# A change to a kernel

A Trainium2 kernel in raw Bass for eight cores. Each change is traced through the code before it is run; then its result is given, and at the end why.

## The inputs

From the reference program:

~~~python
D_MODEL = 2048
BATCH = 8
SEQ = 2048
DEPTH = 1
N_META = 16
POOL_WIDTH = D_MODEL // 2
POOL_WINDOWS = (2, 4, 8, 16)
N_POOL_GROUPS = len(POOL_WINDOWS)
POOL_GROUP_DIM = POOL_WIDTH // N_POOL_GROUPS
CONV_WIDTH = D_MODEL // 2
CONV_KERNEL = 31
D_FF = 4 * D_MODEL
IN_COLS = POOL_WIDTH + 2 * CONV_WIDTH + 2 * D_MODEL
RMS_EPS = 1e-6
LN_EPS = 1e-5
def setup_inputs(seed: int = 0) -> dict:
    key = jax.random.key(seed)
    ks = jax.random.split(key, 24)
    f32 = jnp.float32
    n = lambda k, shape, s: jax.random.normal(k, shape, f32) * s
    gain = lambda k, shape: 1.0 + 0.05 * jax.random.normal(k, shape, f32)
    return {
        "x": jax.random.normal(ks[0], (BATCH, SEQ, D_MODEL), f32),
        "meta": n(ks[1], (N_META, D_MODEL), 1.0),
        "g_pre_mix": gain(ks[2], (DEPTH, D_MODEL)),
        "w_in": n(ks[3], (DEPTH, D_MODEL, IN_COLS), D_MODEL ** -0.5),
        "w_pool_grp": n(ks[4], (DEPTH, N_POOL_GROUPS, POOL_GROUP_DIM, POOL_GROUP_DIM), POOL_GROUP_DIM ** -0.5),
        "pool_scale": gain(ks[5], (DEPTH, POOL_WIDTH)),
        "w_pool_out": n(ks[6], (DEPTH, POOL_WIDTH, D_MODEL), POOL_WIDTH ** -0.5),
        "w_dw": n(ks[7], (DEPTH, CONV_KERNEL, CONV_WIDTH), CONV_KERNEL ** -0.5),
        "b_dw": n(ks[8], (DEPTH, CONV_WIDTH), 0.02),
        "conv_ln_g": gain(ks[9], (DEPTH, CONV_WIDTH)),
        "conv_ln_b": n(ks[10], (DEPTH, CONV_WIDTH), 0.02),
        "w_conv_out": n(ks[11], (DEPTH, CONV_WIDTH, D_MODEL), CONV_WIDTH ** -0.5),
        "w_o": n(ks[12], (DEPTH, D_MODEL, D_MODEL), D_MODEL ** -0.5),
        "g_post_mix": gain(ks[13], (DEPTH, D_MODEL)),
        "g_pre_mlp": gain(ks[14], (DEPTH, D_MODEL)),
        "w_up": n(ks[15], (DEPTH, D_MODEL, D_FF), D_MODEL ** -0.5),
        "w_down": n(ks[16], (DEPTH, D_FF, D_MODEL), D_FF ** -0.5),
        "g_post_mlp": gain(ks[17], (DEPTH, D_MODEL)),
    }
~~~

## The kernel

This version passes the check below. Parts that the changes do not touch are left out, as marked.

~~~python
import contextlib
import numpy as np
import concourse.bass as bass
import concourse.mybir as mybir
from concourse.bass_utils import run_bass_kernel_spmd
F32 = mybir.dt.float32
BF16 = mybir.dt.bfloat16
AF = mybir.ActivationFunctionType
ALU = mybir.AluOpType
AX = mybir.AxisListType
D = 2048
SEQ = 2048
NMETA = 16
CW = 1024
KCONV = 31
TP = 1024
NPASS = SEQ // TP
RMS_EPS = 1e-6
# ... lines 19 to 30 left out
    def up(self, sem, *step):
        n = self.now.get(sem, 0) + 1
        self.now[sem] = n
        assert self.value.setdefault((sem,) + step, n) == n, (sem, step)
        return 1
    def at(self, sem, *step):
        if self.strict:
            return self.value[(sem,) + step]
        return self.value.get((sem,) + step, 1)
class Dry:
    def then_inc(self, sem, n):
        return self
    def wait_ge(self, sem, n):
        return self
# ... lines 45 to 48 left out
def build_program():
    nc = bass.Bass("TRN2", target_bir_lowering=False, dynamic_dma_scratch_size=DMA_SCRATCH)
    def din(name, shape):
        return nc.dram_tensor(name, list(shape), F32, kind="ExternalInput").ap()
    x_d = din("x", [16, 128, SEQ])
# ... lines 54 to 63 left out
    h_d = nc.dram_tensor("h_keep", [16, 128, SEQ], F32, kind="Internal").ap()
# ... lines 65 to 72 left out
        at = ptr[0]
# ... lines 74 to 76 left out
    wdw = cst[:, 0:248]
    gpm, gpl, gqm, gql = (cst[:, 248 + 16 * i:264 + 16 * i] for i in range(4))
    psc, bdw, lng, lnb = (cst[:, 312 + 8 * i:320 + 8 * i] for i in range(4))
# ... lines 80 to 83 left out
    wgrp = sb(room(4096), [128, 4, 2, 256], BF16, "wgrp")
# ... lines 85 to 93 left out
    U = sb(U0, [128, 2, 16, 512], BF16, "u")
    F = sb(F0, [128, 2, 16, 512], F32, "f")
# ... lines 96 to 98 left out
    hid = sb(H0, [128, 16, TP], BF16, "hid")
    cc = sb(H0, [128, 8, TP], F32, "cc")
    pB = [[sb(H0 + 4096 * j + 2048 * h, [128, 512], BF16, f"pB{j}_{h}") for j in range(8)] for h in range(2)]
    hsq = sb(H0, [128, 8, 512], F32, "hsq")
    vst = sb(H0 + 16384, [128, 2, TP], F32, "vst")
    sgst = sb(H0 + 24576, [128, 2, TP], F32, "sgst")
    aa = sb(A0, [128, 8, 1056], BF16, "aa")
    pA = sb(P0, [128, 8, TP], BF16, "pA")
    def piece(i, name):
        return sb(S0 + 2048 * i, [128, 512], F32, name)
# ... lines 109 to 120 left out
    i_r = [r_o, piece(7, "ri1")]
    xsq0 = [accY, accH]
    metaT = sb(S0 + 2048, [128, 16, 16], F32, "metaT")
    msq = sb(S0 + 3072, [128, 16, 16], F32, "msq")
# ... lines 125 to 127 left out
    mss = sb(S0 + 1536, [128, 16], F32, "mss")
    mrt = sb(S0 + 1600, [128, 16], F32, "mrt")
# ... lines 130 to 140 stand in the diff
    users = [[] for _ in range(8)]
    def add_tile(name, src, slot):
        i = len(tiles)
        tile_no[name] = i
        tiles.append(src)
# ... lines 146 to 150 left out
    for s in range(NPASS):
        ahead = [((kind, s, t), w_in_d[IN_AT[kind] + t]) for kind, t in FRONT]
# ... lines 153 to 157 left out
        for i, (name, src) in enumerate(ahead):
# ... lines 159 to 163 left out
        for i, (name, src) in enumerate(back):
# ... lines 165 to 169 left out
    def cols(s, h):
        return slice(s * TP + h * 512, s * TP + h * 512 + 512)
# ... lines 172 to 175 left out
    LAST = NPASS - 1
    T = Counts()
    BK = {}
    with contextlib.ExitStack() as es:
        def semaphore(name):
            return es.enter_context(nc.semaphore("s_" + name))
        mm_done, act_done, dve_done = semaphore("mm_done"), semaphore("act_done"), semaphore("dve_done")
        tile_in = [semaphore(f"tile{i}") for i in range(8)]
        x0_in = [semaphore(f"x0_{i}") for i in range(8)]
        x1_in = [semaphore(f"x1_{i}") for i in range(4)]
# ... lines 186 to 191 stand in the diff
        cst_in, meta_in, wgrp_in = (semaphore(n) for n in ("cst_in", "meta_in", "wgrp_in"))
# ... lines 193 to 203 stand in the diff
            def take(i, step, by):
                if freed[i] is not None:
# ... lines 206 to 210 left out
            def next_bank(step, by):
                i = ring[0] % 6
                ring[0] += 1
                return take(i, step, by)
            def arrive(name):
                i = tile_no[name]
                e.wait_ge(tile_in[slot_of[i]], 16 * slot_use[i])
                return slots[slot_of[i]]
            def leave(name):
                T.value[("mm", "tile", tile_no[name])] = T.now["mm"]
            def group(step, by, w, n, c0, nk, rhs, pace=None, cols_n=512):
                bk = next_bank(step, by)
                for k in range(nk):
                    if pace is not None:
                        pace(k)
                    inst = e.matmul(bk[:, 0:cols_n], lhsT=w[:, k * n + c0:k * n + c0 + 128], rhs=rhs(k), start=(k == 0),
                                    stop=(k == nk - 1))
                inst.then_inc(mm_done, T.up("mm", *step))
            def raw_tile(kind, h, w):
# ... lines 230 to 237 stand in the diff
                        if k == 15:
                            inst.then_inc(mm_done, T.up("mm", *steps[oc]))
            def meta_group(kind, j, w, c0, i):
                step = ("m" + kind, j)
                bk = take(6 + i, step, "act")
                for k in range(16):
                    inst = e.matmul(bk[:, 0:16], lhsT=w[:, k * 256 + c0:k * 256 + c0 + 128], rhs=uTm[:, k, :],
                                    start=(k == 0), stop=(k == 15))
                inst.then_inc(mm_done, T.up("mm", *step))
# ... lines 247 to 256 left out
            def in_tile(kind, s, t, w, halves):
                for h in halves:
                    for oc in range(2):
                        group((kind, s, 2 * t + oc, h), "act", w, 256, oc * 128, 16, lambda k: U[:, h, k, :], u_pace(s, h))
            def in_tile_pairs(kind, s, t, w):
                for oc in range(2):
                    for h in range(2):
                        group((kind, s, 2 * t + oc, h), "act", w, 256, oc * 128, 16, lambda k: U[:, h, k, :], u_pace(s, h))
# ... lines 265 to 268 left out
            for s in range(NPASS):
                if s == 0:
# ... lines 271 to 280 left out
                    for (kind, t), w in zip(RAW, held):
                        raw_tile(kind, 1, w)
                        if kind == "g":
                            e.wait_ge(dve_done, T.at("dve", "a0", 1, 15))
                            ones_sum(("N1", 0, 1), accH, "act")
                    e.wait_ge(dve_done, T.at("dve", "uTm"))
                    for (kind, t), w in zip(RAW, held):
# ... lines 288 to 300 stand in the diff
                    leave((kind, s, t))
                    if s > 0 and (kind, t) == ("v", 0):
                        e.wait_ge(dve_done, T.at("dve", "af", s - 1, 1, 15))
# ... lines 304 to 323 stand in the diff
                        e.wait_ge(act_done, T.at("act", "grp", s, 7, 1))
                    for j in (2 * pr, 2 * pr + 1):
                        group(("ya", s, h, j), "dve", w, 512, (j % 4) * 128, 8, lambda k: pA[:, k, h * 512:(h + 1) * 512])
                    if pr % 2 == 1:
                        leave(("po", s, h, pr // 2))
# ... lines 329 to 402 left out
                for g, (h, c0, n) in enumerate(groups(s)):
                    for t in range(8):
# ... lines 405 to 412 left out
                        if t == 0 and g > 0:
                            h0, d0, n0 = groups(s)[g - 1]
# ... lines 415 to 417 left out
            h, c0, n = groups(LAST)[last]
            e.wait_ge(dve_done, T.at("dve", "af", LAST, last, 15))
            ones_sum(("NF", LAST, last), (accY, accH)[h][:, c0:c0 + n], "act", 6, n)
        def scalar(e):
            def root(step, dst, n=512, bias=eps[:, 0:1]):
# ... lines 423 to 448 stand in the diff
                bk = bank_of(kind, s, j, h)
                half = slice(h * 512, (h + 1) * 512)
                if kind == "v":
                    if j >= 2:
                        e.wait_ge(dve_done, T.at("dve", "glu", s, j - 2))
                    e.activation(out=vst[:, j % 2, half], in_=bk, func=AF.Copy).then_inc(
                        act_done, T.up("act", "v", s, j, h))
                elif kind == "g":
                    if j >= 2:
                        e.wait_ge(dve_done, T.at("dve", "glu", s, j - 2))
                    e.activation(out=sgst[:, j % 2, half], in_=bk, func=AF.Sigmoid).then_inc(
                        act_done, T.up("act", "g", s, j, h))
                elif kind == "z":
                    if j >= 4:
                        e.wait_ge(dve_done, T.at("dve", "zkeep", s, j - 4))
                    elif s == 0:
                        e.wait_ge(dve_done, T.at("dve", "u", 0, 0, 15))
                    else:
                        e.wait_ge(out_kept[0], 64 * s)
# ... lines 468 to 477 stand in the diff
                e.wait_ge(mm_done, T.at("mm", "m" + kind, j))
                bk = bank_of("m" + kind, j)
                if kind == "v":
                    e.activation(out=vm[:, j, :], in_=bk[:, 0:16], func=AF.Copy).then_inc(act_done, T.up("act", "mv", j))
                elif kind == "g":
                    e.activation(out=sgm[:, j, :], in_=bk[:, 0:16], func=AF.Sigmoid).then_inc(
                        act_done, T.up("act", "mg", j))
                else:
                    e.activation(out=halo_z[:, j, :], in_=bk[:, 1:16], func=AF.Copy).then_inc(
                        act_done, T.up("act", "mz", j))
# ... lines 488 to 495 left out
            def ln_root(s, h):
                e.wait_ge(dve_done, T.at("dve", "lnq", s, h))
                e.activation(out=acq, in_=acq, func=AF.Sqrt, bias=eps[:, 1:2]).then_inc(act_done, T.up("act", "lnsd", s, h))
            def ln_silu(s, h, j):
                e.wait_ge(dve_done, T.at("dve", "lnscale", s, h, j))
                e.activation(out=pB[h][j], in_=cc[:, j, h * 512:(h + 1) * 512], func=AF.Silu, scale=lng[:, j:j + 1],
                             bias=lnb[:, j:j + 1]).then_inc(act_done, T.up("act", "pB", s, h, j))
            n_hq = 0
            for s in range(NPASS):
                if s == 0:
# ... lines 506 to 509 left out
                            e.activation(out=sgst[:, j, half], in_=sgst[:, j, half], func=AF.Sigmoid).then_inc(
                                act_done, T.up("act", "g", 0, j, h))
# ... lines 512 to 550 stand in the diff
                    if oc == 0:
                        e.wait_ge(dve_done, T.at("dve", "m", s, h, 15))
                    bk = bank_of("y", s, h, oc)
                    e.activation(out=F[:, h, oc, :], in_=bk, func=AF.Copy).then_inc(act_done, T.up("act", "yc", s, h, oc))
                    e.activation(out=bk, in_=bk, func=AF.Square).then_inc(act_done, T.up("act", "yq", s, h, oc))
# ... lines 556 to 567 left out
                def relu(q, jj, h, n):
                    e.wait_ge(mm_done, T.at("mm", "up", s, q, jj, h))
                    if n >= NRS:
                        e.wait_ge(dve_done, T.at("dve", "rs", s, n - NRS))
                    e.activation(out=rs[n % NRS], in_=bank_of("up", s, q, jj, h), func=AF.Relu).then_inc(
                        act_done, T.up("act", "up", s, q, jj, h))
# ... lines 574 to 580 stand in the diff
                    ln_silu(s, 1, j)
                root(("NO", s, 0), r_o)
# ... lines 583 to 615 left out
                for q in range(1, 4):
                    for jj in range(16):
# ... lines 618 to 620 left out
                        if q == 1 and jj == 1:
                            for h in range(2):
                                e.wait_ge(mm_done, T.at("mm", "NH", s, h))
                                e.activation(out=e4[h], in_=bank_of("NH", s, h), func=AF.Square,
                                             scale=4.0 * RMS_EPS ** 0.5 / D, bias=eps[:, 2:3]).then_inc(
                                    act_done, T.up("act", "NH", s, h))
                        if q == 2 and jj == 1 and s + 1 < NPASS:
                            root(("N1", s + 1, 0), n_r[0])
                            root(("N1", s + 1, 1), n_r[1])
# ... lines 630 to 636 stand in the diff
                            e.activation(out=banks[7], in_=rowX[r % 3], func=AF.Square).then_inc(
                                act_done, T.up("act", "q1", s + 1, h, k))
                for g, (h, c0, w) in enumerate(groups(s)):
                    for oc in range(16):
                        part = F[:, h, oc, c0:c0 + w]
# ... lines 642 to 651 left out
            h, c0, w = groups(LAST)[last]
            root(("NF", LAST, last), e4[h][:, c0:c0 + w], w, bias=0.0)
        def vector(e):
            def add(out, a, b, *step):
                return e.tensor_tensor(out=out, in0=a, in1=b, op=ALU.add).then_inc(dve_done, T.up("dve", *step))
# ... lines 657 to 661 left out
            e.memset(eps[:, 0:1], RMS_EPS)
            e.memset(eps[:, 1:2], LN_EPS)
# ... lines 664 to 673 stand in the diff
                acc = xsq0[h]
                e.wait_ge(act_done, T.at("act", "q0", h, k))
                if k > 1:
                    e.wait_ge(dve_done, T.at("dve", "a0", h, k - 1))
                add(acc, acc, hsq[:, (h * 16 + k) % 8, :], "a0", h, k)
            def scaled(h, k):
                if k == 0:
                    e.wait_ge(mm_done, T.at("mm", "z", 0, 1, h))
                e.scalar_tensor_tensor(out=U[:, h, k, :], in0=F[:, h, k, :], scalar=gpm[:, k:k + 1], in1=i_r[h],
                                       op0=ALU.mult, op1=ALU.mult).then_inc(dve_done, T.up("dve", "u", 0, h, k))
            def raw_evict(kind, h):
                half = slice(h * 512, (h + 1) * 512)
# ... lines 686 to 692 stand in the diff
                    e.tensor_tensor(out=out, in0=bank_of(kind, 0, j, h), in1=i_r[h], op=ALU.mult).then_inc(
                        dve_done, T.up("dve", kind, 0, j, h))
# ... lines 695 to 728 stand in the diff
            for k in range(16):
                scaled(1, k)
            raw_evict("z", 1)
            def tail(s, h, k):
                if k < 16:
# ... lines 734 to 743 stand in the diff
                e.wait_ge(act_done, T.at("act", "fg", LAST, g, 4 * i + 3))
                e.tensor_tensor(out=part, in0=part, in1=e4[h][:, c0:c0 + w].unsqueeze(1).broadcast_to([128, 4, w]),
                                op=ALU.mult).then_inc(dve_done, T.up("dve", "fr", LAST, g, i))
                if c0 == 0:
# ... lines 748 to 750 left out
            for s in range(NPASS):
# ... lines 752 to 755 left out
                def glu(j):
# ... lines 757 to 771 left out
                    if s + 1 < NPASS:
                        e.wait_ge(dve_done, T.at("dve", "ahalo", s, j))
                        e.tensor_copy(out=halo_a[:, j, :], in_=aa[:, j, 1024:1054]).then_inc(
                            dve_done, T.up("dve", "akeep", s, j))
                def tap(j, k, c0, n):
# ... lines 777 to 790 stand in the diff
                    for k in range(k0, k1):
# ... lines 792 to 799 stand in the diff
                        e.wait_ge(dve_done, T.at("dve", "z", s, j, 1))
# ... lines 801 to 806 left out
                    src = z
                    for i in range(j // 2 + 1):
# ... lines 809 to 811 left out
                        src = pt[i % 2]
# ... lines 813 to 816 left out
                def sum_c(h, j):
                    half = slice(h * 512, (h + 1) * 512)
                    e.wait_ge(dve_done, T.at("dve", "tap", s, j, h, KCONV - 1))
                    if j > 1:
                        e.wait_ge(dve_done, T.at("dve", "acs", s, h, j - 1))
                    add(acs, cc[:, 0, half] if j == 1 else acs, cc[:, j, half], "acs", s, h, j)
                def sum_q(h, j):
                    e.wait_ge(act_done, T.at("act", "csq", s, h, j))
                    if j > 1:
                        e.wait_ge(dve_done, T.at("dve", "acq", s, h, j - 1))
                    add(acq, acq, csq[j % 2], "acq", s, h, j)
# ... lines 828 to 890 left out
                def square_hid(q, jj, h, n):
                    e.wait_ge(act_done, T.at("act", "up", s, q, jj, h))
                    e.tensor_tensor(out=hid[:, jj, h * 512:(h + 1) * 512], in0=rs[n % NRS], in1=rs[n % NRS],
                                    op=ALU.mult).then_inc(dve_done, T.up("dve", "hid", s, q, jj, h))
# ... lines 895 to 922 stand in the diff
                sum_q(0, 5)
                sum_c(0, 6)
# ... lines 925 to 957 stand in the diff
                gate_a(1, 0)
# ... lines 959 to 993 left out
                for q in range(1, 4):
# ... lines 995 to 1001 left out
                    if q < 3:
                        for oc in range(16):
                            for h in range(2):
# ... lines 1005 to 1007 left out
                                if q == 1 and s + 1 < NPASS:
                                    i = oc * 2 + h
                                    hh, k = i // 16, i % 16
# ... lines 1011 to 1017 left out
                def f_sum(g, oc):
                    h, c0, w = groups(s)[g]
                    acc = (accY, accH)[h][:, c0:c0 + w]
                    e.wait_ge(act_done, T.at("act", "fq", s, g, oc))
                    if oc > 0:
                        e.wait_ge(dve_done, T.at("dve", "af", s, g, oc - 1))
                    add(acc, bank_of("dn3", s, g, oc)[:, 0:w], e4[h][:, c0:c0 + w] if oc == 0 else acc, "af", s, g, oc)
# ... lines 1025 to 1033 stand in the diff
                    for oc in range(17):
                        if oc < 16:
                            part = F[:, h, oc, c0:c0 + w]
                            e.wait_ge(mm_done, T.at("mm", "dn3", s, g, oc))
# ... lines 1038 to 1054 left out
            h, c0, w = groups(LAST)[last]
            inverse(e4[h][:, c0:c0 + w], "NF", LAST, last)
            for i in range(4):
                last_tail(last, i)
# ... lines 1059 to 1069 stand in the diff
                    e.wait_ge(mm_done, T.at("mm", "tile", slot_before[i]))
                if i in after_conv:
                    for j in (4, 5, 6, 7):
                        e.wait_ge(dve_done, T.at("dve", "tap", after_conv[i], j, 1, KCONV - 1))
                if i in after_pool:
                    e.wait_ge(mm_done, T.at("mm", "ya", after_pool[i], 1, 15))
                e.dma_start(out=slots[slot_of[i]], in_=src).then_inc(tile_in[slot_of[i]], 16)
        def sync(e):
            e.dma_start(out=cst, in_=cst_d).then_inc(cst_in, 16)
            for g in range(8):
# ... lines 1080 to 1085 stand in the diff
            def keep_out(s, h, g):
# ... lines 1087 to 1104 stand in the diff
                    if k >= 8:
                        e.wait_ge(dve_done, T.at("dve", "h", s, 0, k - 8))
# ... lines 1107 to 1133 stand in the diff
            e.wait_ge(mm_done, T.at("mm", "up", LAST, 3, 15, 1))
            def last_rows(h, i):
                e.dma_start(out=rowU[:, 4 * i:4 * i + 4, :],
                            in_=h_d[4 * i:4 * i + 4].rearrange("k p t -> p k t")[:, :, cols(LAST, h)]).then_inc(
# ... lines 1138 to 1199 left out
~~~

## The check

Each version is built for the chip and then run in the instruction-level simulator with its race detector on. The run must end, and the outputs must be finite and agree with the reference within bounds. A version can fail by a data race, a semaphore race, a deadlock, NaN or inf, wrong values, a read of memory that it has not written, or a refusal by the build. The simulator fills memory that was never written with NaN and refuses most reads of bytes that still belong to an earlier tile.

## Change 1, to the kernel above

~~~diff
--- before.py
+++ after.py
@@ -130,11 +130,13 @@
     rowA = [cc[:, i, 0:512] for i in range(8)]
     rowB = [sb(H0 + 16384 + 2048 * i, [128, 512], F32, f"rowB{i}") for i in range(8)]
     rowX = [piece(2 + i, f"rowX{i}") for i in range(3)]
+    rowV = [piece(2 + i, f"rowV{i}") for i in range(6)]
     rowU = sb(U0, [128, 16, 512], F32, "rowU")
     banks = [nc.alloc_psum_tensor(f"pb{i}", [128, 512], F32).ap() for i in range(8)]
-    GATES = [(kind, t) for t in range(8) for kind in ("ga", "gb")]
-    FRONT = [("v", 0), ("g", 0), ("z", 0), ("z", 1), ("v", 1), ("g", 1), ("z", 2), ("z", 3), ("v", 2), ("g", 2),
-             ("v", 3), ("g", 3)] + GATES
+    GATES = [(kind, t) for t in range(8) for kind in ("ga", "gb") if (kind, t) != ("gb", 1)]
+    FRONT = [("v", 0), ("g", 0), ("z", 0), ("z", 1), ("gb", 1), ("v", 1), ("g", 1), ("z", 2), ("z", 3), ("v", 2),
+             ("g", 2), ("v", 3), ("g", 3)] + GATES
+    FULL, LATE = (0, 1, 2, 3, 4, 5), (6, 7)
     IN_AT = {"z": 0, "v": 4, "g": 8, "ga": 12, "gb": 20}
     RAW = FRONT[:3]
     tiles, tile_no, slot_of, slot_use, slot_before = [], {}, [], [], []
@@ -186,6 +188,7 @@
         rowA_in = [semaphore(f"rowA{i}") for i in range(8)]
         rowB_in = [semaphore(f"rowB{i}") for i in range(8)]
         rowX_in = [semaphore(f"rowX{i}") for i in range(3)]
+        rowV_in = [semaphore(f"rowV{i}") for i in range(6)]
         rowU_in = [semaphore(f"rowU{i}") for i in range(4)]
         h_kept = [semaphore(f"h_kept{i}") for i in range(2)]
         out_kept = [semaphore(f"out_kept{i}") for i in range(2)]
@@ -193,11 +196,10 @@
         block = es.enter_context(nc.Block())
         def bank_of(*step):
             return banks[BK.get(step, 0)]
-        def rowX_no(kind, s, h, k):
-            per_pass = 64 + 32
-            at = {"X": 0, "U": 32, "H": 64}[kind]
-            assert s < LAST or kind != "H"
-            return (s - 1 if kind != "H" else s) * per_pass + at + h * 16 + k
+        def rowX_no(s, h, k):
+            return (s - 1) * 32 + h * 16 + k
+        def rowV_no(kind, s, h, k):
+            return ((s - 1) * 64 if kind == "U" else s * 64 + 32) + h * 16 + k
         def tensor(e):
             ring = [0]
             freed = [None] * 8
@@ -230,8 +232,10 @@
                 steps = [(kind, 0, oc, h) for oc in range(2)]
                 bks = [next_bank(step, "dve") for step in steps]
                 for k in range(16):
-                    if kind == "v":
+                    if kind == "v" and h == 0:
                         e.wait_ge(dve_done, T.at("dve", "ux", h, k))
+                    elif kind == "v":
+                        e.wait_ge(act_done, T.at("act", "ux", h, k))
                     for oc in range(2):
                         inst = e.matmul(bks[oc], lhsT=w[:, k * 256 + oc * 128:k * 256 + oc * 128 + 128], rhs=U[:, h, k, :],
                                         start=(k == 0), stop=(k == 15))
@@ -288,13 +292,31 @@
                         for oc in range(2):
                             meta_group(kind, oc, w, oc * 128, oc)
                         leave((kind, 0, t))
-                n_gate = 0
-                for kind, t in FRONT[3 if s == 0 else 0:]:
+                    pair = [(kind, t, arrive((kind, 0, t))) for kind, t in FRONT[3:5]]
+                    for h in range(2):
+                        for kind, t, w in pair:
+                            in_tile(kind, 0, t, w, (h,))
+                    for oc in range(2):
+                        meta_group("z", 2 + oc, pair[0][2], oc * 128, oc)
+                    for kind, t, w in pair:
+                        leave((kind, 0, t))
+                def group_maps():
+                    if s == 0:
+                        e.wait_ge(wgrp_in, 16)
+                    for g in range(4):
+                        e.wait_ge(dve_done, T.at("dve", "dsb", s, 2 * g + 1))
+                        for h in range(2):
+                            for dj in range(2):
+                                bk = next_bank(("grp", s, 2 * g + dj, h), "act")
+                                for kc in range(2):
+                                    inst = e.matmul(bk, lhsT=wgrp[:, g, kc, dj * 128:(dj + 1) * 128],
+                                                    rhs=pA[:, 2 * g + kc, h * 512:(h + 1) * 512], start=(kc == 0),
+                                                    stop=(kc == 1))
+                                inst.then_inc(mm_done, T.up("mm", "grp", s, 2 * g + dj, h))
+                n_gate = 1 if s == 0 else 0
+                for kind, t in FRONT[5 if s == 0 else 0:]:
                     w = arrive((kind, s, t))
-                    if s == 0 and (kind, t) == ("z", 1):
-                        in_tile(kind, s, t, w, (0, 1))
-                    else:
-                        in_tile_pairs(kind, s, t, w)
+                    in_tile_pairs(kind, s, t, w)
                     if s == 0 and kind in ("v", "g", "z"):
                         for oc in range(2):
                             meta_group(kind, 2 * t + oc, w, oc * 128, oc)
@@ -304,20 +326,10 @@
                         ones_sum(("NF", s - 1, 1), accH, "act")
                     if kind in ("ga", "gb"):
                         n_gate += 1
-                        if n_gate == 13:
+                        if n_gate == 11:
+                            group_maps()
+                        if n_gate == (15 if s == 0 else 14):
                             ln_sums(s, 0)
-                if s == 0:
-                    e.wait_ge(wgrp_in, 16)
-                for g in range(4):
-                    e.wait_ge(dve_done, T.at("dve", "dsb", s, 2 * g + 1))
-                    for h in range(2):
-                        for dj in range(2):
-                            bk = next_bank(("grp", s, 2 * g + dj, h), "act")
-                            for kc in range(2):
-                                inst = e.matmul(bk, lhsT=wgrp[:, g, kc, dj * 128:(dj + 1) * 128],
-                                                rhs=pA[:, 2 * g + kc, h * 512:(h + 1) * 512], start=(kc == 0),
-                                                stop=(kc == 1))
-                            inst.then_inc(mm_done, T.up("mm", "grp", s, 2 * g + dj, h))
                 def pooled(h, pr):
                     w = arrive(("po", s, h, pr // 2))
                     if pr == 0 and h == 0:
@@ -423,26 +435,34 @@
                 e.wait_ge(mm_done, T.at("mm", *step))
                 e.activation(out=dst, in_=bank_of(*step)[:, 0:n], func=AF.Sqrt, scale=1.0 / D,
                              bias=bias).then_inc(act_done, T.up("act", *step))
+            def x_square(h, k):
+                n = h * 16 + k
+                if k == 0:
+                    dst = xsq0[h]
+                else:
+                    if n >= 8 and (n - 8) % 16:
+                        e.wait_ge(dve_done, T.at("dve", "a0", (n - 8) // 16, (n - 8) % 16))
+                    dst = hsq[:, n % 8, :]
+                e.activation(out=dst, in_=F[:, h, k, :], func=AF.Square).then_inc(act_done, T.up("act", "q0", h, k))
             e.wait_ge(dve_done, T.at("dve", "consts"))
-            for h in range(2):
-                for k in range(16):
-                    if h == 0:
-                        e.wait_ge(x0_in[k // 2], 16)
-                    else:
-                        e.wait_ge(x1_in[k // 4], 16)
-                    n = h * 16 + k
-                    if k == 0:
-                        dst = xsq0[h]
-                    else:
-                        if n >= 8 and (n - 8) % 16:
-                            e.wait_ge(dve_done, T.at("dve", "a0", (n - 8) // 16, (n - 8) % 16))
-                        dst = hsq[:, n % 8, :]
-                    e.activation(out=dst, in_=F[:, h, k, :], func=AF.Square).then_inc(act_done, T.up("act", "q0", h, k))
-                if h == 0:
-                    e.wait_ge(meta_in, 16)
-                    e.activation(out=msq, in_=metaT, func=AF.Square).then_inc(act_done, T.up("act", "msq"))
-                    root(("N1", 0, 0), i_r[0])
-                    root(("NM",), mrt, 16)
+            e.wait_ge(cst_in, 16)
+            for k in range(16):
+                e.wait_ge(x0_in[k // 2], 16)
+                x_square(0, k)
+            e.wait_ge(meta_in, 16)
+            e.activation(out=msq, in_=metaT, func=AF.Square).then_inc(act_done, T.up("act", "msq"))
+            for k in range(8):
+                e.wait_ge(x1_in[k // 4], 16)
+                e.activation(out=U[:, 1, k, :], in_=F[:, 1, k, :], func=AF.Copy, scale=gpm[:, k:k + 1]).then_inc(
+                    act_done, T.up("act", "ux", 1, k))
+            root(("N1", 0, 0), i_r[0])
+            root(("NM",), mrt, 16)
+            for k in range(8, 16):
+                e.wait_ge(x1_in[k // 4], 16)
+                e.activation(out=U[:, 1, k, :], in_=F[:, 1, k, :], func=AF.Copy, scale=gpm[:, k:k + 1]).then_inc(
+                    act_done, T.up("act", "ux", 1, k))
+            for k in range(16):
+                x_square(1, k)
             root(("N1", 0, 1), i_r[1])
             def in_evict(kind, s, j, h):
                 e.wait_ge(mm_done, T.at("mm", kind, s, j, h))
@@ -468,10 +488,13 @@
                     e.activation(out=zx[j % 4][:, 15 + h * 512:527 + h * 512], in_=bk, func=AF.Copy).then_inc(
                         act_done, T.up("act", "z", s, j, h))
                 else:
-                    if j == 0:
+                    if j == 2 and kind == "gb":
+                        if s == 0:
+                            e.wait_ge(dve_done, T.at("dve", "u", 0, h, 15))
+                        else:
+                            e.wait_ge(out_kept[h], 64 * s)
+                    elif j == 0:
                         e.wait_ge(dve_done, T.at("dve", "zkeep", s, 7))
-                        if s > 0:
-                            e.wait_ge(out_kept[1], 64 * s)
                     e.activation(out=(gsa if kind == "ga" else gsb)[h][:, j, :], in_=bk, func=AF.Sigmoid).then_inc(
                         act_done, T.up("act", kind, s, j, h))
             def meta_evict(kind, j):
@@ -512,39 +535,63 @@
                     for kind, t in RAW:
                         for j in range(2):
                             meta_evict(kind, j)
+                def first_tap(j):
+                    e.wait_ge(dve_done, T.at("dve", "ahalo", s, j if j < 4 else 7))
+                    e.activation(out=cc[:, j, :], in_=aa[:, j, 0:TP], func=AF.Identity,
+                                 scale=wdw[:, j * KCONV:j * KCONV + 1], bias=bdw[:, j:j + 1]).then_inc(
+                        act_done, T.up("act", "tap0", s, j))
+                def group_evict():
+                    for g in range(4):
+                        for h in range(2):
+                            e.wait_ge(mm_done, T.at("mm", "grp", s, 2 * g + 1, h))
+                            for dj in range(2):
+                                j = 2 * g + dj
+                                e.activation(out=pA[:, j, h * 512:(h + 1) * 512], in_=bank_of("grp", s, j, h),
+                                             func=AF.Copy, scale=psc[:, j:j + 1]).then_inc(
+                                    act_done, T.up("act", "grp", s, j, h))
                 n_gate = 0
-                for kind, t in FRONT[3 if s == 0 else 0:]:
-                    if s == 0 and (kind, t) == ("z", 1):
+                if s == 0:
+                    for h in range(2):
+                        for kind, t in FRONT[3:5]:
+                            for oc in range(2):
+                                in_evict(kind, 0, 2 * t + oc, h)
+                        if h == 0:
+                            first_tap(0)
+                            first_tap(1)
+                    for oc in range(2):
+                        meta_evict("z", 2 + oc)
+                    n_gate = 1
+                for kind, t in FRONT[5 if s == 0 else 0:]:
+                    for oc in range(2):
                         for h in range(2):
-                            for oc in range(2):
-                                in_evict(kind, s, 2 * t + oc, h)
-                    else:
-                        for oc in range(2):
-                            for h in range(2):
-                                in_evict(kind, s, 2 * t + oc, h)
+                            in_evict(kind, s, 2 * t + oc, h)
                     if s == 0 and kind in ("v", "g", "z"):
                         for oc in range(2):
                             meta_evict(kind, 2 * t + oc)
                     if s > 0 and (kind, t) == ("v", 0):
                         root(("NF", s - 1, 1), e4[1], bias=0.0)
+                    if s > 0 and (kind, t) == ("z", 1):
+                        first_tap(0)
+                        first_tap(1)
+                    if (kind, t) == ("z", 3):
+                        first_tap(2)
+                        first_tap(3)
                     if kind in ("ga", "gb"):
                         n_gate += 1
-                        if n_gate in (1, 6, 9, 12):
-                            j = {1: 0, 6: 2, 9: 4, 12: 6}[n_gate]
+                        if n_gate in (4, 6):
+                            first_tap(n_gate)
+                            first_tap(n_gate + 1)
+                        square_at = {3: 0, 8: 2, 12: 4, 15 if s == 0 else 13: 6}
+                        if n_gate in square_at:
+                            j = square_at[n_gate]
                             conv_square(s, 0, j)
                             conv_square(s, 0, j + 1)
-                        if n_gate == 14:
-                            ln_root(s, 0)
-                for g in range(4):
-                    for h in range(2):
-                        e.wait_ge(mm_done, T.at("mm", "grp", s, 2 * g + 1, h))
-                        for dj in range(2):
-                            j = 2 * g + dj
-                            e.activation(out=pA[:, j, h * 512:(h + 1) * 512], in_=bank_of("grp", s, j, h), func=AF.Copy,
-                                         scale=psc[:, j:j + 1]).then_inc(act_done, T.up("act", "grp", s, j, h))
-                    ln_silu(s, 0, 2 * g)
-                    ln_silu(s, 0, 2 * g + 1)
-                for j in range(4):
+                        if n_gate == 11:
+                            group_evict()
+                ln_root(s, 0)
+                for j in range(8):
+                    ln_silu(s, 0, j)
+                for j in range(6):
                     conv_square(s, 1, j)
                 def y_evict(h, oc):
                     e.wait_ge(mm_done, T.at("mm", "y", s, h, oc))
@@ -574,7 +621,7 @@
                 for oc in range(16):
                     y_evict(0, oc)
                     if oc == 11:
-                        for j in range(4, 8):
+                        for j in LATE:
                             conv_square(s, 1, j)
                 ln_root(s, 1)
                 for j in range(8):
@@ -630,7 +677,7 @@
                     if q == 1 and s + 1 < NPASS:
                         for i in range(32):
                             h, k = i // 16, i % 16
-                            r = rowX_no("X", s + 1, h, k)
+                            r = rowX_no(s + 1, h, k)
                             e.wait_ge(rowX_in[r % 3], 16 * (r // 3 + 1))
                             if i > 0:
                                 e.wait_ge(dve_done, T.at("dve", "a1", s + 1, (i - 1) // 16, (i - 1) % 16))
@@ -664,10 +711,7 @@
             e.memset(eps[:, 2:3], 4.0 * RMS_EPS ** 1.5)
             e.memset(halo_a, 0.0).then_inc(dve_done, T.up("dve", "consts"))
             def raw_u(h, k):
-                if h == 0:
-                    e.wait_ge(x0_in[k // 2], 16)
-                else:
-                    e.wait_ge(x1_in[k // 4], 16)
+                e.wait_ge(x0_in[k // 2], 16)
                 e.tensor_scalar(out=U[:, h, k, :], in0=F[:, h, k, :], scalar1=gpm[:, k:k + 1], scalar2=None,
                                 op0=ALU.mult).then_inc(dve_done, T.up("dve", "ux", h, k))
             def x_sum(h, k):
@@ -686,7 +730,7 @@
                 for j in range(2):
                     e.wait_ge(mm_done, T.at("mm", kind, 0, j, h))
                     if kind == "z":
-                        e.wait_ge(dve_done, T.at("dve", "u", 0, 0, 15))
+                        e.wait_ge(dve_done, T.at("dve", "u", 0, 0, 4))
                         out = zx[j][:, 15 + h * 512:527 + h * 512]
                     else:
                         out = (vst if kind == "v" else sgst)[:, j, half]
@@ -695,34 +739,30 @@
             e.wait_ge(cst_in, 16)
             for k in range(16):
                 raw_u(0, k)
-                if k >= 5:
-                    x_sum(0, k - 4)
-            for k in range(12, 16):
+                if k >= 10:
+                    x_sum(0, k - 9)
+            for k in range(7, 16):
                 x_sum(0, k)
             e.wait_ge(act_done, T.at("act", "msq"))
             e.tensor_reduce(out=mss, in_=msq.rearrange("p k t -> p t k"), axis=AX.X, op=ALU.add).then_inc(
                 dve_done, T.up("dve", "mss"))
-            for k in range(4):
-                raw_u(1, k)
             inverse(i_r[0], "N1", 0, 0)
             raw_evict("v", 0)
             raw_evict("g", 0)
-            for k in range(4, 12):
-                raw_u(1, k)
             inverse(mrt, "NM")
             e.tensor_tensor(out=msq, in0=metaT, in1=mrt.unsqueeze(1).broadcast_to([128, 16, 16]), op=ALU.mult).then_inc(
                 dve_done, T.up("dve", "mscale"))
             e.wait_ge(dve_done, T.at("dve", "mscale"))
             e.tensor_tensor(out=uTm, in0=msq, in1=gpm.unsqueeze(2).broadcast_to([128, 16, 16]), op=ALU.mult).then_inc(
                 dve_done, T.up("dve", "uTm"))
-            for k in range(1, 12):
-                x_sum(1, k)
-            for k in range(12, 16):
-                raw_u(1, k)
-                x_sum(1, k)
-            for k in range(16):
+            for k in range(5):
                 scaled(0, k)
             raw_evict("z", 0)
+            for k in range(5, 16):
+                scaled(0, k)
+                x_sum(1, k - 4)
+            for k in range(12, 16):
+                x_sum(1, k)
             inverse(i_r[1], "N1", 0, 1)
             raw_evict("v", 1)
             raw_evict("g", 1)
@@ -734,10 +774,10 @@
                     e.scalar_tensor_tensor(out=F[:, h, k, :], in0=F[:, h, k, :], scalar=gql[:, k:k + 1], in1=e4[h],
                                            op0=ALU.mult, op1=ALU.mult).then_inc(dve_done, T.up("dve", "fr", s, h, k))
                 if k > 0:
-                    n = rowX_no("H", s, h, k - 1)
-                    e.wait_ge(rowX_in[n % 3], 16 * (n // 3 + 1))
+                    n = rowV_no("H", s, h, k - 1)
+                    e.wait_ge(rowV_in[n % 6], 16 * (n // 6 + 1))
                     e.wait_ge(dve_done, T.at("dve", "fr", s, h, k - 1))
-                    add(F[:, h, k - 1, :], F[:, h, k - 1, :], rowX[n % 3], "fin", s, h, k - 1)
+                    add(F[:, h, k - 1, :], F[:, h, k - 1, :], rowV[n % 6], "fin", s, h, k - 1)
             def last_tail(g, i):
                 h, c0, w = groups(LAST)[g]
                 part = F[:, h, 4 * i:4 * i + 4, c0:c0 + w]
@@ -777,14 +817,12 @@
                     w = wdw[:, j * KCONV + k:j * KCONV + k + 1]
                     out = cc[:, j, c0:c0 + n]
                     h = 0 if n == 512 and c0 == 0 else 1
-                    if k == 0:
-                        e.wait_ge(dve_done, T.at("dve", "ahalo", s, j))
-                        e.tensor_scalar(out=out, in0=aa[:, j, c0:c0 + n], scalar1=w, scalar2=bdw[:, j:j + 1],
-                                        op0=ALU.mult, op1=ALU.add).then_inc(dve_done, T.up("dve", "tap", s, j, h, 0))
+                    if k == 1:
+                        e.wait_ge(act_done, T.at("act", "tap0", s, j))
                     else:
                         e.wait_ge(dve_done, T.at("dve", "tap", s, j, h, k - 1))
-                        e.scalar_tensor_tensor(out=out, in0=aa[:, j, c0 + k:c0 + k + n], scalar=w, in1=out, op0=ALU.mult,
-                                               op1=ALU.add).then_inc(dve_done, T.up("dve", "tap", s, j, h, k))
+                    e.scalar_tensor_tensor(out=out, in0=aa[:, j, c0 + k:c0 + k + n], scalar=w, in1=out, op0=ALU.mult,
+                                           op1=ALU.add).then_inc(dve_done, T.up("dve", "tap", s, j, h, k))
                     if n == TP:
                         T.value[("dve", "tap", s, j, 0, k)] = T.now.get("dve", 1)
                 def taps(js, k0, k1):
@@ -792,8 +830,8 @@
                         for j in js:
                             tap(j, k, 0, TP)
                 def half_taps(h, js, n0, n1):
-                    for n in range(n0, min(n1, KCONV * len(js))):
-                        tap(js[n % len(js)], n // len(js), h * 512, 512)
+                    for n in range(n0, min(n1, (KCONV - 1) * len(js))):
+                        tap(js[n % len(js)], 1 + n // len(js), h * 512, 512)
                 def pool(j):
                     z = zx[j % 4]
                     if s == 0 and j < 2:
@@ -895,28 +933,28 @@
                     T.value[("dve", "rs", s, n)] = T.now.get("dve", 1)
                 glu(0)
                 glu(1)
-                taps((0, 1), 0, 16)
+                taps((0, 1), 1, 16)
                 for j in range(4):
                     pool(j)
                 glu(2)
                 glu(3)
                 taps((0, 1), 16, KCONV)
+                glu(4)
+                glu(5)
                 for j in range(4, 8):
                     pool(j)
-                glu(4)
-                glu(5)
-                taps((2, 3), 0, 16)
+                taps((2, 3), 1, 10)
                 glu(6)
                 glu(7)
-                taps((2, 3), 16, KCONV)
+                taps((2, 3), 10, KCONV)
                 sum_c(0, 1)
                 sum_q(0, 1)
-                half_taps(0, (4, 5), 0, 64)
+                taps((4, 5), 1, KCONV)
                 sum_c(0, 2)
                 sum_c(0, 3)
                 sum_q(0, 2)
                 sum_q(0, 3)
-                half_taps(0, (6, 7), 0, 64)
+                half_taps(0, LATE, 0, 60)
                 sum_c(0, 4)
                 sum_c(0, 5)
                 sum_q(0, 4)
@@ -925,33 +963,29 @@
                 sum_c(0, 7)
                 sum_q(0, 6)
                 sum_q(0, 7)
-                late = (4, 5, 6, 7)
-                half_taps(1, late, 0, 12)
+                ahead = 4 if s == 0 else 16
+                half_taps(1, LATE, 0, ahead)
                 ln_stats(0)
-                half_taps(1, late, 12, 16)
+                half_taps(1, LATE, ahead, ahead + 4)
                 inverse(acq, "lnsd", s, 0)
                 for j in range(9):
                     if j < 8:
                         ln_shift(0, j)
                     if j > 0:
                         ln_scale(0, j - 1)
-                half_taps(1, late, 16, 28)
                 for pr in range(8):
                     gate_a(0, pr)
-                    half_taps(1, late, 28 + 4 * pr, 30 + 4 * pr)
+                    if 1 <= pr < 6:
+                        sum_c(1, pr)
+                        sum_q(1, pr)
+                    else:
+                        half_taps(1, LATE, ahead + 4 + 2 * (pr if pr == 0 else pr - 5), ahead + 6 + 2 * (pr if pr == 0 else pr - 5))
                     gate_b(0, pr)
-                    half_taps(1, late, 30 + 4 * pr, 32 + 4 * pr)
-                sum_c(1, 1)
-                sum_c(1, 2)
-                sum_c(1, 3)
-                sum_q(1, 1)
-                sum_q(1, 2)
-                sum_q(1, 3)
                 for oc in range(16):
-                    half_taps(1, late, 60 + 7 * oc, 67 + 7 * oc)
+                    half_taps(1, LATE, ahead + 10 + 5 * oc, ahead + 15 + 5 * oc)
                     y_sum(0, oc)
                     if oc == 9:
-                        for j in (4, 5, 6, 7):
+                        for j in LATE:
                             sum_c(1, j)
                             sum_q(1, j)
                 ln_stats(1)
@@ -1025,9 +1059,9 @@
                     T.value[("dve", "dn3", s, g, oc)] = T.now.get("dve", 1)
                 def next_u(i):
                     h, k = i // 16, i % 16
-                    r = rowX_no("U", s + 1, h, k)
-                    e.wait_ge(rowX_in[r % 3], 16 * (r // 3 + 1))
-                    e.scalar_tensor_tensor(out=U[:, h, k, :], in0=rowX[r % 3], scalar=gpm[:, k:k + 1],
+                    r = rowV_no("U", s + 1, h, k)
+                    e.wait_ge(rowV_in[r % 6], 16 * (r // 6 + 1))
+                    e.scalar_tensor_tensor(out=U[:, h, k, :], in0=rowV[r % 6], scalar=gpm[:, k:k + 1],
                                            in1=n_r[h], op0=ALU.mult, op1=ALU.mult).then_inc(
                         dve_done, T.up("dve", "u", s + 1, h, k))
                 for g, (h, c0, w) in enumerate(groups(s)):
@@ -1059,11 +1093,11 @@
         def gpsimd(e):
             for i, src in enumerate(tiles):
                 if i == 1:
-                    e.wait_ge(x0_in[5], 16)
+                    e.wait_ge(x0_in[2], 16)
                 if i == 2:
                     e.wait_ge(x0_in[7], 16)
                 if i == 3:
-                    e.wait_ge(x1_in[2], 16)
+                    e.wait_ge(x1_in[1], 16)
                 if i == 5:
                     e.dma_start(out=wgrp.rearrange("p a b c -> p (a b c)"), in_=w_grp_d).then_inc(wgrp_in, 16)
                 if slot_before[i] is not None:
@@ -1080,6 +1114,7 @@
                 e.dma_start(out=F[:, 0, 2 * g:2 * g + 2, :],
                             in_=x_d[2 * g:2 * g + 2].rearrange("k p t -> p k t")[:, :, cols(0, 0)]).then_inc(x0_in[g], 16)
             e.dma_start(out=metaT.rearrange("p k t -> p (k t)"), in_=meta_d).then_inc(meta_in, 16)
+            e.wait_ge(tile_in[1], 16)
             for g in range(4):
                 e.dma_start(out=F[:, 1, 4 * g:4 * g + 4, :],
                             in_=x_d[4 * g:4 * g + 4].rearrange("k p t -> p k t")[:, :, cols(0, 1)]).then_inc(x1_in[g], 16)
@@ -1087,18 +1122,21 @@
                 e.wait_ge(dve_done, T.at("dve", "fin", s, h, 4 * g + 3))
                 e.dma_start(out=out_d[4 * g:4 * g + 4].rearrange("k p t -> p k t")[:, :, cols(s, h)],
                             in_=F[:, h, 4 * g:4 * g + 4, :]).then_inc(out_kept[h], 16)
-            def row_x(kind, s, h, k, src):
-                n = rowX_no(kind, s, h, k)
+            def row_x(s, h, k):
+                n = rowX_no(s, h, k)
                 if n >= 3:
-                    at = (n - 3) % 96
-                    p, hh, kk = (n - 3) // 96, at % 32 // 16, at % 16
+                    e.wait_ge(act_done, T.at("act", "q1", s, (n - 3) % 32 // 16, (n - 3) % 16))
+                e.dma_start(out=rowX[n % 3], in_=x_d[k][:, cols(s, h)]).then_inc(rowX_in[n % 3], 16)
+            def row_v(kind, s, h, k):
+                n = rowV_no(kind, s, h, k)
+                if n >= 6:
+                    p, at = (n - 6) // 64, (n - 6) % 64
                     if at < 32:
-                        e.wait_ge(act_done, T.at("act", "q1", p + 1, hh, kk))
-                    elif at < 64:
-                        e.wait_ge(dve_done, T.at("dve", "u", p + 1, hh, kk))
+                        e.wait_ge(dve_done, T.at("dve", "u", p + 1, at // 16, at % 16))
                     else:
-                        e.wait_ge(dve_done, T.at("dve", "fin", p, hh, kk))
-                e.dma_start(out=rowX[n % 3], in_=src[k][:, cols(s, h)]).then_inc(rowX_in[n % 3], 16)
+                        e.wait_ge(dve_done, T.at("dve", "fin", p, at % 32 // 16, at % 16))
+                src = x_d if kind == "U" else h_d
+                e.dma_start(out=rowV[n % 6], in_=src[k][:, cols(s, h)]).then_inc(rowV_in[n % 6], 16)
             for s in range(NPASS):
                 e.wait_ge(mm_done, T.at("mm", "yb", s, 0, 15))
                 for k in range(16):
@@ -1107,27 +1145,28 @@
                     e.dma_start(out=rowA[k % 8], in_=x_d[k][:, cols(s, 0)]).then_inc(rowA_in[k % 8], 16)
                 e.wait_ge(mm_done, T.at("mm", "yb", s, 1, 15))
                 for k in range(16):
-                    if k == 8:
-                        e.wait_ge(dve_done, T.at("dve", "h", s, 0, 15))
-                        e.dma_start(out=h_d.rearrange("k p t -> p k t")[:, :, cols(s, 0)], in_=F[:, 0, :, :]).then_inc(
-                            h_kept[0], 16)
                     if k < 8:
                         e.wait_ge(dve_done, T.at("dve", "h", s, 0, 12 + k // 2))
                     else:
                         e.wait_ge(dve_done, T.at("dve", "h", s, 1, k - 8))
                     e.dma_start(out=rowB[k % 8], in_=x_d[k][:, cols(s, 1)]).then_inc(rowB_in[k % 8], 16)
+                e.dma_start(out=h_d.rearrange("k p t -> p k t")[:, :, cols(s, 0)], in_=F[:, 0, :, :]).then_inc(
+                    h_kept[0], 16)
                 e.wait_ge(dve_done, T.at("dve", "h", s, 1, 15))
                 e.dma_start(out=h_d.rearrange("k p t -> p k t")[:, :, cols(s, 1)], in_=F[:, 1, :, :]).then_inc(
                     h_kept[1], 16)
                 if s < LAST:
                     e.wait_ge(dve_done, T.at("dve", "ah", s, 1, 15))
-                    for kind in ("X", "U"):
-                        for h in range(2):
-                            for k in range(16):
-                                row_x(kind, s + 1, h, k, x_d)
                     for h in range(2):
                         for k in range(16):
-                            row_x("H", s, h, k, h_d)
+                            row_x(s + 1, h, k)
+                    e.wait_ge(dve_done, T.at("dve", "hid", s, 3, 15, 1))
+                    for h in range(2):
+                        for k in range(16):
+                            row_v("U", s + 1, h, k)
+                    for h in range(2):
+                        for k in range(16):
+                            row_v("H", s, h, k)
                             if k % 4 == 3 and k > 3:
                                 keep_out(s, h, k // 4 - 1)
                         keep_out(s, h, 3)
~~~

### Trace

1. Inventory, in diff order.
   - `rowV`: six F32 pieces 2 to 7. They overlap `rowX` (pieces 2 to 4) and `ri1` (piece 7).
   - `FRONT`: `("gb", 1)` moves to fifth place. `FULL` and `LATE` are new.
   - Six `rowV_in` semaphores; row numbering is split in two.
   - `raw_tile` h=1 waits on ACT `ux`.
   - PE: the (z,1)/(gb,1) pair goes half by half; `group_maps` moves to gate 11; `ln_sums` moves to gate 15 or 14.
   - ACT: it makes U half 1. `first_tap` writes `cc`; squares and `group_evict` move; gb j=2 has its own waits.
   - DVE: tap 0 is removed, the z eviction waits for u 4, and sums and half taps are rescheduled.
   - GpSimd and sync: load pacing, later `h_kept[0]`, `row_x` and `row_v`.

2. Counts. `GATES` has 15 entries and `FRONT` is 13 + 15 = 28, as before. Pass 0 starts `n_gate` at 1 and has 15 gates after `FRONT[5:]`, reaching 16. Pass 1 counts gb1 in the loop and also reaches 16. PE and ACT both reach 11 after the same tile, so group maps and evictions keep the same order.

3. Do the startup loads close a cycle? Tile 1 waits `x0_in[2]`, tile 2 waits `x0_in[7]`, and sync waits `tile_in[1]` before the x1 loads. The x0 loads are already issued, so tile 1 can land. Tile 3 waits `x1_in[1]`, after that. The slot map is left out; tile 1 in slot 1 is assumed. No cycle appears.

4. U half 1 on ACT. `e.activation(out=U[:, 1, k, :] ... scale=gpm[:, k:k + 1])` has a new `cst_in` wait and an `x1_in` wait. PE v h=1 waits `act ux 1 k`. ACT places k=8..15 after roots N1 and NM. Could PE reach v h=1 before NM? The old DVE ux 12..15 followed `inverse(mrt, "NM")`, so the unchanged PE order already had NM first. `scaled(1, 0)` overwrites U after mm z 0 1 1. DVE reads F half 1 after i_r[1], whose root follows the ACT copies into U that waited for x1.

5. Square ring. Half 0: `x_square(0, 9)` waits a0(0,1), which DVE issues at raw_u k=10, dependent on loads only. Half 1: n=25 waits a0(1,1), issued after `scaled(0, 5)`. DVE sums 1..6 then 7..15 in half 0, and 1..11 then 12..15 in half 1; all are covered.

6. Is zx[0..1] safe after only u(0,0,4)? F rows 0..4 are 10240 bytes. Two F32 rows of about 1039 columns take about 8.3 KiB, which fits if `zx` starts at F0. The declaration is left out.

7. Pair banks. Raw work takes 12 ring banks, so pair h=0 takes 0..3 and h=1 takes 4, 5, 0, 1. Banks 4 and 5 are released by `raw_evict("z", 1)`, which follows `scaled(1, k)` and waits on PE only for raw z. ACT `first_tap(0)` between the halves waits ahalo 0. DVE reaches glu(0) after `raw_evict("z", 1)` with sigmoids and v/g meta evictions already earlier on ACT. No cycle.

8. gb j=2,3 early, while `zx` still lives. Its waits, u(0,h,15) and `out_kept[h]` at 64, cover F's former contents. Does it overlap zx[3]? If gsb[0] starts 16 KiB into F, columns j=2,3 start at 18432, past about 16.6 KiB of zx; gb 0 stays behind zkeep 7. Those lines are left out. The later ga wait lost `out_kept[1]`, but the earlier gb eviction on strict FIFO ACT already took it.

9. `first_tap`. vst and sgst lie at H0+16384 and H0+24576, which are cc[4..5] and cc[6..7]. `j if j < 4 else 7` makes taps 4..7 wait for the last glu, closing that overlap. cc[0..3] shared hsq, whose sums are earlier on DVE. Input is BF16 SBUF, output F32 SBUF, with [128,1] scale and bias, which the Trainium skill's ScalarE page allows. The first DVE tap waits `act tap0`, and later ones wait k-1.

10. ACT/DVE order. z 4..7 need zkeep 0..3, and pools 0..3 precede glu(2). After (z,3), ACT waits ahalo 2 and 3, whose v/g are already evicted. v 6 waits glu(4), available after g 4. Ga0 waits zkeep 7; pools 4..7 follow glu(5). Gate 3 squares 0,1 after taps (0,1). Gate 4 waits ahalo 7 with v/g 6,7 ready. Gates 8 and 12 need acq 1..3, each fed by earlier squares. LATE half 0 has tap0 from gate 6. `ln_sums` at 14 in pass 1 needs squares from 13; in pass 0 both sit at 15, and ACT needs only tile 15's groups, issued before the PE wait. Closed.

11. Group maps at gate 11 need dsb 7. DVE has passed pool(7) before ahalo 7, which ACT needed at gate 4. `group_evict` waits dj=1, later than dj=0 on PE, so its in-place pA write follows both reads.

12. Half-tap coverage. Half 0: n=0..59 gives k=1..30 for 6 and 7. Half 1, pass 0: 0..7, then 8..9 at pr 0, 10..13 at pr 6,7, then 14+5·oc. At oc=9 it is 59..63, clipped to 59, just before the LATE sums. Pass 1 starts 12 ahead. Squares 4,5 of half 1 wait acq 2,3, made in gates 2,3 without later ACT work. Squares 6,7 follow y_evict 11, whose bank needs only y_sum(5); closed.

13. Rings. H row 0 is n=32, slot 2, and waits for n=26, u(1,1,10). H half 0 k=7 is n=39; `keep_out` group 0 waits fin 3, whose row is issued. `rowV` starts after hid(3,15,1), following the q=1 reads of `rowX` on ACT and the last rs reads. Pieces 5 to 7 are probably rs, but their other names are left out.

14. Delayed `h_kept[0]` now follows rowB row 15, waiting h(s,1,7). Nothing printed makes h depend on it; hid shares H0 with rowB, so down projection work comes later.

15. Weighing: no printed line yields a cycle, missing tap or unordered reuse. The riskiest new access is gb j=2,3 written beside live `zx`, closed as far as visible by the u(0,h,15) and `out_kept[h]` waits; placement of it, pool temporaries and pieces 5 to 7 is unseen. A data race there is the main remaining risk. The forecast is a pass.

Verdict before the run: it passes the check (chance of passing: 77 in 100).

### Result

The version passed the check. It also gave the right result on a Trainium2 chip.

## Why change 1 passed

A near version failed with a data race:

~~~text
RaceCondition: Single-core race (core 0)
WRITE(cc_26_68) without proper synchronization with prior op READ(vst_44_86) which is DVE instruction #249, but this WRITE is only synchronized with DVE instructions through #229.
Prior Instruction I-19623 : DVE TensorTensor out=[dt.bfloat16@aa_46_88_set+6366:[[8448, 128], [1, 1024]]] in=[dt.float32@vst_44_86_set:[[2048, 128], [1, 1024]], dt.float32@sgst_45_87_set:[[2048, 128], [1, 1024]]] op=AluOpType.mult  update:S[s_dve_done]++1
[cut]
~~~

From that version to this one:

~~~diff
--- before.py
+++ after.py
@@ -537,5 +537,5 @@
                             meta_evict(kind, j)
                 def first_tap(j):
-                    e.wait_ge(dve_done, T.at("dve", "ahalo", s, j))
+                    e.wait_ge(dve_done, T.at("dve", "ahalo", s, j if j < 4 else 7))
                     e.activation(out=cc[:, j, :], in_=aa[:, j, 0:TP], func=AF.Identity,
                                  scale=wdw[:, j * KCONV:j * KCONV + 1], bias=bdw[:, j:j + 1]).then_inc(
@@ -582,6 +582,7 @@
                             first_tap(n_gate)
                             first_tap(n_gate + 1)
-                        if n_gate in (3, 8, 12, 15):
-                            j = {3: 0, 8: 2, 12: 4, 15: 6}[n_gate] if s == 0 else {3: 0, 8: 2, 12: 4, 15: 6}[n_gate]
+                        square_at = {3: 0, 8: 2, 12: 4, 15 if s == 0 else 13: 6}
+                        if n_gate in square_at:
+                            j = square_at[n_gate]
                             conv_square(s, 0, j)
                             conv_square(s, 0, j + 1)
~~~

The weakest place is the move of tap 0 from DVE to ACT. `vst` starts at H0+16384 and `cc` rows are 4096 bytes, so `cc[4]` and `cc[5]` lie on `vst`, and `cc[6]` and `cc[7]` on `sgst`. In the old kernel DVE wrote tap 0 of rows 4 to 7 itself, after `glu(7)` in its own stream. ACT is a separate engine and needs a semaphore.

The near version waited only for `ahalo` of the same j. Its message shows a DVE multiply into `aa` at +6366, which is 6·1056+30, so j=6, reading `vst` from its first slot. That slot is `cc[4]`. The cut message does not print the writer, but in the printed code `first_tap` is the only ACT instruction that writes `cc`, so the unordered write is `first_tap(4)`: it was synchronized through DVE #229, while the read is #249. The line `j if j < 4 else 7` waits for the last halo, which follows every glu read.

The second differing hunk moves the pass 1 squares 6,7 from gate 15 to 13. PE runs `ln_sums(s, 0)` at gate 14 there. With squares at 15, ACT would likely need a tile that PE issues only after those sums: a cycle, not run by itself. The rule comes from the code's addresses, the message, and the skill's overview that engines synchronize only through semaphores.

The trace in hindsight. The forecast was right. Step 9 decided it: it recounted the `vst`/`sgst` overlap and closed it with `j if j < 4 else 7`, the very line that the near version lacks. Step 10 covered the gate order of squares against `ln_sums` in both passes. Steps 6 and 8 slip in a unit: 1039 F32 columns are 4156 bytes, so two rows are about 8.1 KiB and four about 16.2 KiB, not 8.3 and 16.6, and both comparisons still hold. Steps 3, 6, 8 and 13 rested on left-out lines: the slot map, the place of `zx` and `gsb` in F, and the other names on pieces 5 to 7. The pass settles these doubts for the checker, and the chip run gave the right result. It does not confirm the assumed addresses themselves.

To carry over. When the first write of an accumulator moves to another engine and its bytes alias a staging buffer, check that the new wait covers the last reader of the alias, not only the producer of its own input; then check any moved squares against the PE step that consumes their sums, pass by pass.
